# A change to a kernel

A Trainium2 kernel in Tile. Each change is traced through the code before it is run; then its result is given, and at the end why.

## The inputs

From the reference program:

~~~python
D_MODEL = 1024
BATCH = 1
SEQ = 512
DEPTH = 1
DEC_BATCH = 1
DEC_SEQ = 512
PAST_LEN = 128
PLE_DIM = 256
M_HEADS = 4
M_QK = 128
M_V = 256
M_CHUNK = 64
M_CONV = 5
A_HEADS = 8
A_NOPE = 128
A_ROPE = 64
A_V = 128
Q_LORA = 256
KV_LORA = 256
ROPE_THETA = 10000.0
Q_BLOCK = 128
D_FF = -(-(8 * D_MODEL) // (3 * 256)) * 256
EPS = 1e-6
M_QK_W = 2 * M_HEADS * M_QK
M_V_W = M_HEADS * M_V
M_GATE_W = 4 * M_HEADS
MERGE_W = 2 * D_MODEL
IN_SIZES = (M_QK_W, M_V_W, M_V_W, M_GATE_W, Q_LORA, KV_LORA, A_ROPE, MERGE_W)
IN_W = M_QK_W + 2 * M_V_W + M_GATE_W + Q_LORA + KV_LORA + A_ROPE + MERGE_W
kernel_name = "hybrid_mlstm_mla_encoder"
_drawn_inputs = setup_inputs
def setup_inputs(seed: int = 0) -> dict:
    key = jax.random.key(seed)
    ks = jax.random.split(key, 32)
    def nrm(k, shape, scale):
        return jax.random.normal(k, shape, jnp.float32) * scale
    def gain(k, shape):
        return 1.0 + 0.05 * jax.random.normal(k, shape, jnp.float32)
    i_bias = nrm(ks[10], (DEPTH, 2 * M_HEADS), 0.1)
    f_bias = 3.0 + nrm(ks[11], (DEPTH, 2 * M_HEADS), 0.5)
    return {
        "x_prompt": nrm(ks[0], (BATCH, SEQ, D_MODEL), 1.0),
        "x_sample": nrm(ks[1], (DEC_BATCH, DEC_SEQ, D_MODEL), 1.0),
        "p_prompt": nrm(ks[2], (DEPTH, BATCH, SEQ, PLE_DIM), 1.0),
        "p_sample": nrm(ks[3], (DEPTH, DEC_BATCH, DEC_SEQ, PLE_DIM), 1.0),
        "g_mix": gain(ks[4], (DEPTH, D_MODEL)),
        "w_in": nrm(ks[5], (DEPTH, D_MODEL, IN_W), D_MODEL ** -0.5),
        "b_gate": jnp.concatenate([i_bias, f_bias], axis=-1),
        "conv_w": nrm(ks[6], (DEPTH, M_CONV, M_QK_W), M_CONV ** -0.5),
        "g_mhead": gain(ks[7], (DEPTH, M_V_W)),
        "w_mo": nrm(ks[8], (DEPTH, M_V_W, D_MODEL), M_V_W ** -0.5),
        "g_q": gain(ks[9], (DEPTH, Q_LORA)),
        "w_uq": nrm(ks[12], (DEPTH, Q_LORA, A_HEADS * (A_NOPE + A_ROPE)), Q_LORA ** -0.5),
        "g_kv": gain(ks[13], (DEPTH, KV_LORA)),
        "w_ukv": nrm(ks[14], (DEPTH, KV_LORA, A_HEADS * (A_NOPE + A_V)), KV_LORA ** -0.5),
        "w_ao": nrm(ks[15], (DEPTH, A_HEADS * A_V, D_MODEL), (A_HEADS * A_V) ** -0.5),
        "w_out": nrm(ks[16], (DEPTH, D_MODEL, D_MODEL), D_MODEL ** -0.5),
        "g_ffn": gain(ks[17], (DEPTH, D_MODEL)),
        "w_gate": nrm(ks[18], (DEPTH, D_MODEL, D_FF), D_MODEL ** -0.5),
        "w_up": nrm(ks[19], (DEPTH, D_MODEL, D_FF), D_MODEL ** -0.5),
        "w_down": nrm(ks[20], (DEPTH, D_FF, D_MODEL), D_FF ** -0.5),
        "w_ple": nrm(ks[21], (DEPTH, PLE_DIM, D_MODEL), PLE_DIM ** -0.5),
        "w_ple_gate": nrm(ks[22], (DEPTH, D_MODEL, D_MODEL), D_MODEL ** -0.5),
        "g_final": gain(ks[23], (D_MODEL,)),
    }
def setup_inputs(seed=0):
    import zlib
    import numpy as np
    out = dict(_drawn_inputs(seed))
    spreads = {}
    factors = {'g_mhead': 17.293, 'g_q': 8.0, 'g_kv': 8.0, 'g_ffn': 6.006}
    for name, (base, spread) in spreads.items():
        noise = np.random.default_rng([zlib.crc32(name.encode()), seed]).standard_normal(out[name].shape)
        drawn = base * np.exp(spread * noise) if base else spread * noise
        out[name] = __import__('jax').numpy.asarray(drawn.astype(out[name].dtype))
    for name, factor in factors.items():
        out[name] = (out[name] * factor).astype(out[name].dtype)
    return out
~~~

## The kernel

This version passes the check below. Parts that the changes do not touch are left out, as marked.

~~~python
from contextlib import ExitStack
import concourse.bass as bass
import concourse.tile as tile
from concourse import mybir
from concourse._compat import with_exitstack
F32 = mybir.dt.float32
F32R = mybir.dt.float32r
I32 = mybir.dt.int32
AF = mybir.ActivationFunctionType
ALU = mybir.AluOpType
PSUM = bass.MemoryType.PSUM
DRAM = bass.MemoryType.DRAM
P = 128
T = 512
NB = T // P
G = 2
D = 1024
KD = D // P
# ... lines 19 to 26 left out
COLS = dict(
# ... lines 28 to 37 left out
for _i in range(2):
    W8[f"cq{_i}"] = 25 + _i
# ... lines 40 to 54 left out
def encoder_kernel(ctx: ExitStack, tc: tile.TileContext, a):
# ... lines 56 to 69 left out
    V, S, E, GP = (Engine(e) for e in (nc.vector, nc.scalar, nc.tensor, nc.gpsimd))
    cp = ctx.enter_context(tc.tile_pool(name="const", bufs=1))
    sm = ctx.enter_context(tc.tile_pool(name="sm", bufs=1))
    dr = ctx.enter_context(tc.tile_pool(name="dr", bufs=1, space=DRAM))
    ids = [0]
    def nm(s):
        ids[0] += 1
        return f"{s}_{ids[0]}"
    class Slots:
        def __init__(self, name, side=None, **bufs):
            self.ctx = ExitStack()
            self.pool = self.ctx.enter_context(tc.tile_pool(name=name, bufs=1, side=side, reuse_waits="tile"))
            self.bufs = bufs
        def __call__(self, tag, n, dt=F32, shape=(P, T)):
            return self.pool.tile(list(shape), dt, name=nm(n), tag=tag, bufs=self.bufs[tag])
        def close(self):
            self.ctx.close()
    WP = Slots("WP", wst=2, whi=2, wlo=2)
    EV = Slots("EV", ch=2, bk=2)
    class Banks:
        def __init__(self, name, bufs, tags):
            self.ctx = ExitStack()
            self.pool = self.ctx.enter_context(tc.tile_pool(name=name, bufs=1, space=PSUM, reuse_waits="tile"))
            self.bufs = bufs
            self.tags = {n: t for t, ns in tags.items() for n in ns.split()}
        def __call__(self, n):
            t = self.tags[n]
            return self.pool.tile([P, T], F32, name=nm(n), tag=t, bufs=self.bufs[t])
    pb = [None]
    def banks(name, bufs, **tags):
        if pb[0]:
            pb[0].ctx.close()
        pb[0] = Banks(name, bufs, tags) if name else None
    def bank(n="mm"):
        return pb[0](n)
    banks("P1", dict(mm=3, sc=2, tp=2, bc=1), mm="mm", sc="sT nm", tp="ssc tpc vtp ht", bc="rbc")
# ... lines 106 to 117 left out
    S.activation(out=first, in_=one, func=AF.Copy, scale=one)
    rcol = [cp.tile([P, 2 * NB], F32, name=f"rcol{g}") for g in range(G)]
    hg = cp.tile([P, 8], F32, name="hg")
    V.tensor_scalar(out=hg, in0=cols[:, 24:32], scalar1=0.5, scalar2=None, op0=ALU.mult)
# ... lines 122 to 140 left out
        whi, wlo = w
        bk = bank(bn)[:, tok]
# ... lines 143 to 153 left out
    def rsqrt(src, n, scale):
        w = 8 if n <= 8 else 32
        def tl(k, dt=F32, bufs=2):
            return sm.tile([P, w], dt, name=nm(k), tag=f"{k}{w}", bufs=1 if w != 8 or k in ("ri", "ru", "rv") else bufs)[:, :n]
        v = tl("rv") if w == 8 else src
        V.tensor_scalar(out=v, in0=src, scalar1=scale, scalar2=EPS, op0=ALU.mult, op1=ALU.add)
        sh = tl("ri", I32)
        V.tensor_scalar(out=sh, in0=v.bitcast(I32), scalar1=1, scalar2=None, op0=ALU.logical_shift_right)
        y0 = tl("ry", I32) if w == 8 else sh
        V.tensor_scalar(out=y0, in0=sh, scalar1=-1, scalar2=MAGIC, op0=ALU.mult, op1=ALU.add)
        y = y0.bitcast(F32)
        t = tl("rt")
        V.tensor_tensor(out=t, in0=y, in1=y, op=ALU.mult)
        V.tensor_tensor(out=t, in0=t, in1=v, op=ALU.mult)
        t2 = tl("ru")
        V.scalar_tensor_tensor(out=t2, in0=t, scalar=-10.0 / 3, in1=t, op0=ALU.add, op1=ALU.mult)
        y1 = tl("rx") if w == 8 else y
        V.scalar_tensor_tensor(out=y1, in0=t2, scalar=5.0, in1=y, op0=ALU.add, op1=ALU.mult)
        t = tl("rt")
        V.tensor_tensor(out=t, in0=y1, in1=y1, op=ALU.mult)
        V.scalar_tensor_tensor(out=t, in0=t, scalar=-27.0 / 1024, in1=v, op0=ALU.mult, op1=ALU.mult)
        y2 = tl("rw") if w == 8 else t2
        V.scalar_tensor_tensor(out=y2, in0=t, scalar=0.5625, in1=y1, op0=ALU.add, op1=ALU.mult)
        return y2
    def sumsq(pc, sqs, b0=0, nb=NB):
        for i in range(nb):
            for k, q in enumerate(sqs):
                E.matmul(
                    pc[:, 2 * i : 2 * i + 2], q[:, (b0 + i) * P : (b0 + i + 1) * P], ones[:, 0:2],
                    start=k == 0, stop=k == len(sqs) - 1,
                )
    def spread(r, diag, b0=0, nb=NB):
        rh = sm.tile([P, 8], F32R, name=nm("rh"), tag="rh", bufs=2)[:, 0 : 2 * nb]
        V.tensor_copy(out=rh, in_=r)
        rl = sm.tile([P, 8], F32, name=nm("rl"), tag="rl", bufs=2)[:, 0 : 2 * nb]
        V.tensor_tensor(out=rl, in0=r, in1=rh.bitcast(F32), op=ALU.subtract)
        bc = bank("rbc")[:, b0 * P : (b0 + nb) * P]
# ... lines 191 to 200 left out
    def spread_f32(r, b0=0, nb=NB, bn="rbc"):
        bc = bank(bn)
        for i in range(nb):
            E.matmul(
                bc[:, (b0 + i) * P : (b0 + i + 1) * P], r[:, 2 * i : 2 * i + 1].to_broadcast([P, P]), ident,
                start=True, stop=True,
            )
        return bc[:, b0 * P : (b0 + nb) * P]
    def rstd_bank(sqs, n, sl, keep=None, b0=0, nb=NB):
        pc = bank("ssc")
        sumsq(pc, sqs, b0, nb)
# ... lines 212 to 214 left out
        return spread(r, lambda: sl("tr", "diag", F32R), b0, nb)
    class SumSq:
        def __init__(self, sl, tag):
            self.sl, self.tag, self.sq = sl, tag, []
        def add(self, src, keep=False, tok=slice(0, T)):
            q = self.sl(self.tag, "sq")
            S.activation(out=q[:, tok], in_=src[:, tok], func=AF.Square)
            if self.sq and not keep:
                V.tensor_tensor(out=self.sq[0][:, tok], in0=self.sq[0][:, tok], in1=q[:, tok], op=ALU.add)
            else:
                self.sq.append(q)
        def rstd_bank(self, n, b0=0, nb=NB):
            return rstd_bank(self.sq, n, self.sl, None, b0, nb)
    def gsplit(src, gcol, sl, tag, n):
        hi = sl(tag, n + "h", F32R)
        S.activation(out=hi, in_=src, func=AF.Copy, scale=gcol)
        lo = sl(tag, n + "l", F32R)
        V.scalar_tensor_tensor(out=lo, in0=src, scalar=gcol, in1=hi.bitcast(F32), op0=ALU.mult, op1=ALU.subtract)
# ... lines 233 to 235 left out
    MC = Slots("MC", b1=2)
# ... lines 237 to 249 left out
    def raw(bk, sl=LAT):
# ... lines 251 to 256 left out
    wst, wq = (WP("wst", "wst", F32, (P, 1024)) for _ in range(2))
# ... lines 258 to 322 left out
    def hproj(w, g, out, bk=None):
        V.tensor_tensor(out=out, in0=rs1[g], in1=proj1(w, h[g]) if bk is None else bk, op=ALU.mult)
# ... lines 325 to 330 left out
        V.tensor_tensor(out=s, in0=early["gate", g], in1=rs1[g], op=ALU.mult)
        S.activation(out=s, in_=s, func=AF.Identity, bias=col("b_gate"))
# ... lines 333 to 358 left out
    V.scalar_tensor_tensor(out=u, in0=lf, scalar=-1.0, in1=lf, op0=ALU.mult, op1=ALU.min)
    S.activation(out=u, in_=u, func=AF.Exp)
    V.tensor_scalar(out=z, in0=u, scalar1=2.0, scalar2=None, op0=ALU.add)
    V.reciprocal(out=z, in_=z)
    V.tensor_tensor(out=z, in0=u, in1=z, op=ALU.mult)
    V.tensor_tensor(out=u, in0=z, in1=z, op=ALU.mult)
    V.tensor_scalar(out=q, in0=u, scalar1=1.0 / 17, scalar2=None, op0=ALU.mult)
    for n in (15, 13, 11, 9, 7, 5, 3):
        V.scalar_tensor_tensor(out=q, in0=q, scalar=1.0 / n, in1=u, op0=ALU.add, op1=ALU.mult)
    V.scalar_tensor_tensor(out=q, in0=q, scalar=1.0, in1=z, op0=ALU.add, op1=ALU.mult)
    V.tensor_scalar(out=lf, in0=lf, scalar1=0.0, scalar2=None, op0=ALU.min)
    V.scalar_tensor_tensor(out=lf, in0=q, scalar=-2.0, in1=lf, op0=ALU.mult, op1=ALU.add)
# ... lines 371 to 378 left out
        V.tensor_copy(out=dst[0:32], in_=src[0:32])
        V.tensor_copy(out=dst[32:64], in_=src[32:64, ::-1])
# ... lines 381 to 388 left out
    V.tensor_tensor_scan(out=b, data0=rmask, data1=rf, initial=0.0, op0=ALU.mult, op1=ALU.add)
    A = [row(f"A{d}") for d in range(NB)]
    V.tensor_tensor(out=A[0], in0=ri, in1=b, op=ALU.subtract)
    M = row("M")
    mprev = sm.tile([64, 4], F32, name="mprev")
# ... lines 394 to 414 left out
    V.tensor_tensor(out=em, in0=b, in1=M, op=ALU.add)
    S.activation(out=em, in_=em, func=AF.Exp, scale=-1.0)
    V.tensor_scalar(out=M, in0=M, scalar1=-1.0, scalar2=None, op0=ALU.mult)
# ... lines 418 to 435 left out
    def mlstm_proj(hd):
        qk = [[None, None] for _ in range(G)]
        for qi, nme in enumerate(["q", "k"]):
            w = w8(f"{nme}{hd}")
            ch = 4 * qi + hd
            for g in range(G):
# ... lines 442 to 444 left out
                S.activation(out=acc, in_=bk, func=AF.Copy, scale=cw[2])
# ... lines 446 to 451 left out
                S.activation(out=bk, in_=acc, func=AF.Tanh, scale=0.5)
# ... lines 453 to 456 left out
        for g in range(G):
# ... lines 458 to 471 left out
            for i in range(NB):
# ... lines 473 to 475 left out
                S.activation(out=hi_, in_=src, func=AF.Copy, scale=sc)
# ... lines 477 to 481 left out
        for g in range(G):
            (qh, ql), (kh, kl) = qk[g]
            st = []
            for j in range(NB):
# ... lines 486 to 491 left out
                S.activation(out=s, in_=bk, func=AF.Copy, scale=0.25 * P**-0.5)
# ... lines 493 to 495 left out
        for c in range(2):
            w = w8(f"o{2 * hd + c}")
            for g in range(G):
                to[g][c] = hproj(w, g, M1("to", "to"))
                S.activation(out=to[g][c], in_=to[g][c], func=AF.Tanh, scale=0.5)
                hc = hg[:, 2 * hd + c : 2 * hd + c + 1]
                S.activation(out=to[g][c], in_=to[g][c], func=AF.Identity, scale=hc, bias=hc)
        mst[hd] = (sts, va, to)
    def mlstm_chain(hd, g):
# ... lines 505 to 507 left out
        ssq = sm.tile([P, NB], F32, name=nm("ssm"), tag="ssm", bufs=2)
        dn = sm.tile([P, 2 * NB], F32, name=nm("dn"), tag="dn", bufs=2)
        rc = sm.tile([P, 2 * NB], F32, name=nm("rc"), tag="rc", bufs=2)
        for d in range(2):
            rw = 32 * d + 4 * g + hd
            b0 = EV("bk", "b0")
            nc.sync.dma_start(b0, nmd[rw : rw + 1].to_broadcast([P, T]))
            b1 = MC("b1", "b1")
            GP.tensor_tensor(
                out=b1.rearrange("p (a b) -> p a b", a=NB), in0=b0.rearrange("p (a b) -> p a b", a=NB),
# ... lines 518 to 523 left out
            for j in range(NB):
                blocks = range(j, NB) if d == 0 else range(0, j + 1)
                for n, i in enumerate(blocks):
                    src = b1 if i == j else b0
# ... lines 528 to 538 left out
            for i in range(NB):
                js = list(range(0, i + 1)) if d == 0 else list(range(i, NB))
                bk = bank("nm")[:, 0:258]
# ... lines 542 to 556 left out
                V.reciprocal(out=rc[:, e : e + 1], in_=dn[:, e : e + 1])
                if d == 0:
                    S.activation(out=hm[:, i, :], in_=bk[:, 0:256], func=AF.Copy, scale=rc[:, e : e + 1])
                else:
                    V.scalar_tensor_tensor(
                        out=hm[:, i, :], in0=bk[:, 0:256], scalar=rc[:, e : e + 1], in1=hm[:, i, :],
# ... lines 563 to 575 left out
    def lat_norms():
        pairs = [(n, gn, g) for n, gn in (("ckv", "g_kv"), ("cq", "g_q")) for g in range(G)]
# ... lines 578 to 584 left out
        ro = sm.tile([P, 32], F32, name="ro")
# ... lines 586 to 590 left out
        for j, (n, gn, g) in enumerate(pairs):
            c = slice(8 * j, 8 * j + 8)
            V.scalar_tensor_tensor(
                out=r[:, c], in0=r[:, c], scalar=SCALE if n == "cq" else 1.0, in1=rcol[g], op0=ALU.mult, op1=ALU.mult
# ... lines 595 to 609 left out
    def merge_gate(name, dst, c):
        w = w8(f"{name}{c}")
        for g in range(G):
            t = hproj(w, g, EV("bk", "tg"))
            S.activation(out=t, in_=t, func=AF.Tanh, scale=0.5)
# ... lines 615 to 621 left out
    banks("P2", dict(pj=2, sc=3, tp=2, av=1), pj="mm pj", sc="sc", tp="pt", av="av")
# ... lines 623 to 625 left out
    for n in ("cq", "ckv"):
# ... lines 627 to 649 left out
    nc.sync.dma_start(cos, a["cos"])
    sin = Q.pool.tile([P, T], F32, name="sin")
    nc.sync.dma_start(sin, a["sin"])
    def rope_steps(t, s):
        for i in range(2):
            f, o = slice(64 * i, 64 * i + 64), slice(64 - 64 * i, 128 - 64 * i)
            yield V.tensor_tensor(out=s[o], in0=t[f], in1=sin[f], op=ALU.mult)
        yield V.tensor_tensor(out=t, in0=t, in1=cos, op=ALU.mult)
        yield V.tensor_tensor(out=t, in0=t, in1=s, op=ALU.add)
    kst = []
    for g in range(G):
        gs = AX("rt", "gs")
        for i in range(4):
            nc.sync.dma_start(gs[32 * i : 32 * i + 32], gsd[g][32 * (i // 2) : 32 * (i // 2) + 32])
        for _ in rope_steps(gs, AX("rt", "rs")):
            pass
        kh = Q.pool.tile([P, T], F32R, name=f"kh{g}")
        kl = Q.pool.tile([P, T], F32R, name=f"kl{g}")
        S.copy(kh, gs)
        lo_of(kl, gs, kh)
        kst.append((kh, kl))
    halves_ = [(hd, g) for hd in range(AH) for g in range(G)]
    NU = len(halves_)
    was, wload, qn, kn, vn, vts, rots, rsteps, qst, att = ({} for _ in range(10))
    def wa_load(hd):
        wload[hd] = WP("wst", "wst", F32, (P, 1024))
        nc.sync.dma_start(wload[hd][:, 0:768], a["wa"][hd])
    QK, RO = slice(256, 768), slice(0, 256)
    def wa_hi(hd, c):
        if hd not in was:
            was[hd] = [WP(n, n, F32R, (P, 1024)) for n in ("whi", "wlo")]
        S.copy(was[hd][0][:, c], wload[hd][:, c])
    def wa_lo(hd, c):
        hi, lo = was[hd]
        lo_of(lo[:, c], wload[hd][:, c], hi[:, c])
    def wa_split(hd, c):
        wa_hi(hd, c)
        wa_lo(hd, c)
    def rot_proj(m, g):
        t, w = AX("rt", "rp"), AX("rt", "rs")
        S.copy(t, proj1(was[max(2 * m - 1, 0)], lat["cq"][g], 2, 0, "pj"))
        rots[m, g] = (t, w)
        rsteps[m, g] = rope_steps(t, w)
    def rot(m, g, n):
        for _ in range(n):
            next(rsteps[m, g])
    def rot_hi(m, g):
        t, w = rots[m, g]
        S.copy(w.bitcast(F32R), t)
    def rot_lo(m, g):
        t, w = rots[m, g]
        V.tensor_tensor(out=t.bitcast(F32R), in0=t, in1=w, op=ALU.subtract)
    def rot_put(m, g):
        t, w = rots[m, g]
        qst[m, g] = [Q("qst", "qs", F32R) for _ in range(2)]
        for i, st in enumerate(qst[m, g]):
            for b in range(4):
                f = 32 * i + 64 * (b // 2)
                nc.sync.dma_start(st.bitcast(F32)[32 * b : 32 * b + 32], (w, t)[b % 2][f : f + 32])
    def proj_hi(to, u, n, off):
        hd, g = halves_[u]
        bk = proj1(was[hd], lat[n][g], 2, off, "pj")
        hi = Q("qkv", "qh", F32R)
        S.copy(hi, bk)
        to[u] = (hi, Q("qkv", "ql", F32R), bk)
    def proj_lo(to, u):
        hi, lo, bk = to[u]
        lo_of(lo, bk, hi)
    def v_load(u):
        hd, g = halves_[u]
        vt = vts[u] = Q("vt", "avt")
        c = hd % 4 * P
        nc.sync.dma_start(vt.rearrange("p (a b) -> p a b", a=NB), vd[g][hd // 4].rearrange("a p c -> p a c")[:, :, c : c + P])
    def v_split(u):
        vn[u] = [Q("qkv", n, F32R) for n in ("vh", "vl")]
        S.copy(vn[u][0], vts[u])
        lo_of(vn[u][1], vts[u], vn[u][0], V if u == NU - 1 else GP)
    def score(u, i):
        hd, g = halves_[u]
        if i == 0:
# ... lines 730 to 736 stand in the diff
        bk = x["bk"][i] = bank("sc")
        E.matmul(bk, qn[u][0][:, c], kn[u][0], start=True, stop=False)
        E.matmul(bk, qn[u][0][:, c], kn[u][1], start=False, stop=False)
        E.matmul(bk, q2[:, c], kst[g][0], start=False, stop=False)
        E.matmul(bk, q2[:, c], kst[g][1], start=False, stop=False)
        E.matmul(bk, qn[u][1][:, c], kn[u][0], start=False, stop=True)
        V.tensor_reduce(out=x["mx"][:, i : i + 1], in_=bk, axis=mybir.AxisListType.X, op=ALU.max, negate=True)
    def expo(u, i):
        x = att[u]
        p = x["p"][i] = Q("p", "p")
        S.activation(
            out=p, in_=x["bk"][i], func=AF.Exp, bias=x["mx"][:, i : i + 1], accum_out=x["den"][:, i : i + 1]
        )
# ... lines 750 to 756 stand in the diff
            x["ph"] = Q("ph", "aph", F32R, (P, NB, T))
            x["pl"] = Q("pl", "apl", F32R, (P, NB, T))
        tp = bank("pt")
        for j in range(NB):
            E.transpose(tp[:, j * P : (j + 1) * P], x["p"][i][:, j * P : (j + 1) * P], ident)
        x["tp"][i] = tp.rearrange("p (a b) -> p a b", a=NB)
        S.copy(x["ph"][:, :, i * P : (i + 1) * P], x["tp"][i])
    def turn_lo(u, i):
        x, c = att[u], slice(i * P, (i + 1) * P)
        lo_of(x["pl"][:, :, c], x["tp"][i], x["ph"][:, :, c])
    def sums_row(u):
        hd, g = halves_[u]
        x = att[u]
        tp = bank("pt")
        E.transpose(tp[0:NB, 0:P], x["rc"], ident)
        rb = x["rb"] = Q("rb", "rb")
        S.copy(rb[0:NB, 0:P], tp[0:NB, 0:P])
        GP.dma_start(rsd[g][hd], rb[0:NB, 0:P])
        GP.dma_start(rb, rsd[g][hd].rearrange("a p -> (a p)")[None, :].to_broadcast([P, T]))
    def weigh(u):
        x, (vh, vl) = att[u], vn[u]
        ob = x["ob"] = bank("av")
        for j in range(NB):
            c = slice(j * P, (j + 1) * P)
            E.matmul(ob, vh[:, c], x["ph"][:, j], start=j == 0, stop=False)
            E.matmul(ob, vl[:, c], x["ph"][:, j], start=False, stop=False)
        for j in range(NB):
            E.matmul(ob, vh[:, j * P : (j + 1) * P], x["pl"][:, j], start=False, stop=j == NB - 1)
    def weighed(u):
        hd, g = halves_[u]
        x = att[u]
        o = EV("ch", "oz")
        if u >= EVEN:
            S.copy(o, x["ob"])
        else:
            V.tensor_tensor(out=o, in0=x["ob"], in1=x["rb"], op=ALU.mult)
        GP.dma_start(ozd[g][hd], o)
    def load(src, sl=EV, tag="bk", n="ld"):
        t = sl(tag, n)
        nc.sync.dma_start(t, src)
        return t
    late = {}
    NAMES = ("P1", "P2", "P7", "P6", "P5", "Q4", "P3")
    def op(name, n, dt):
        return (H if name in ("P1", "P2", "P7", "P6") else late["OP"])("h", n, dt)
    class Ops:
        def __init__(self, raw, tmp, sums):
            self.raw, self.tmp, self.sums = raw, tmp, sums
            self.r, self.t, self.x = {}, {}, {}
        def get(self, n, k):
            if (n, k) not in self.r:
                self.r[n, k] = self.raw({"a": 0, "b": 1, "c": 0, "d": 1}[n], k + 4 * (n in "cd"))
            return self.r[n, k]
        def part(self, name, k):
            if name in ("P1", "P2", "P3"):
                return self.get({"P1": "a", "P2": "c", "P3": "d"}[name], k)
            add = self.sums(name).tensor_tensor
            if name == "P7":
                t = self.t[k] = self.tmp() or self.get("b", k)
                add(out=t, in0=self.get("b", k), in1=self.get("d", k), op=ALU.subtract)
            elif name == "P6":
                t = self.t[k]
                add(out=t, in0=t, in1=self.get("a", k), op=ALU.subtract)
            elif name == "P5":
                t = self.get("a", k)
                add(out=t, in0=t, in1=self.get("b", k), op=ALU.subtract)
            elif k in self.t:
                t = self.t[k]
                add(out=t, in0=t, in1=self.get("c", k), op=ALU.add)
            else:
                t = self.get("c", k)
                add(out=t, in0=t, in1=self.get("a", k), op=ALU.subtract)
                add(out=t, in0=t, in1=self.get("d", k), op=ALU.subtract)
            return t
        def need(self, name, ks=range(4)):
            x = self.x.setdefault(name, [])
            for k in ks:
                if len(x) == k:
                    src = self.part(name, k)
                    hi = op(name, "xh", F32R)
# ... lines 837 to 851 left out
    class Seven:
# ... lines 853 to 863 left out
        def weights(self, name):
# ... lines 865 to 867 left out
            elif name == "P2":
                src = a12
            elif name == "P7":
# ... lines 871 to 873 left out
            elif name == "P6":
                self.adds.tensor_tensor(out=a11, in0=a11, in1=a21, op=ALU.add)
                src = a11
            elif name == "P5":
                src = a21
            elif name == "Q4":
# ... lines 880 to 884 left out
        def product(self, name):
# ... lines 886 to 890 left out
            b, first = {"P1": ("b1", 1), "P6": ("b1", 0), "P5": ("b1", 0), "P3": ("b1", 0), "P2": ("b0", 1),
                        "P7": ("b2", 1), "Q4": ("b2", 0)}[name]
# ... lines 893 to 895 left out
            sk = dict(skip_group_check=True)
# ... lines 897 to 903 left out
    def chain(quads, head=False, look=4):
# ... lines 905 to 909 left out
            len(quads) - 3: ("P6", "+P1", "P5", "+P2", "Q4", "P3"),
            len(quads) - 2: ("P6", "P7", "P5", "+P1", "Q4", "P3"),
            len(quads) - 1: ("P6", "P7", "P5", "P2", "Q4", "P3"),
        }
        for i in range(1 if head else 0, len(quads)):
            for n in ends.get(i, full):
                if n[0] != "+":
                    order.append((i, n))
                elif i + 1 < len(quads):
                    order.append((i + 1, n[1:]))
        made = {}
        def make(i):
            if i not in made:
                made[i] = quads[i][1]()
        for at, (q, n) in enumerate(order):
            for i, m in order[at : at + look + 1]:
                quads[i][0].need(m)
            for i, _ in order[at : at + 2]:
                make(i)
            made[q].product(n)
    def outputs(put):
        keep = {}
        def out(name, bk):
            if name in ("P1", "P6", "P5"):
                t = late["OP"]("ev", "u")
                S.copy(t, bk["b1"])
                keep[name] = t
            if name in ("P2", "P5", "Q4"):
                t = keep[{"P2": "P1", "P5": "P5", "Q4": "P6"}[name]]
                b = bk["b0" if name == "P2" else "b2"]
                V.tensor_tensor(out=t, in0=b, in1=t, op=ALU.add if name == "P2" else ALU.subtract)
                put({"P2": (0, 0), "P5": (1, 1), "Q4": (1, 0)}[name], t)
            if name == "P3":
                put((0, 1), bk["b1"])
        return out
    evn = [0]
    def ev4(n):
        evn[0] += 1
        return EV(("ch", "bk")[evn[0] % 2], n)
    def load4(src):
        t = ev4("ld")
        nc.sync.dma_start(t, src)
        return t
    stage = [(H, "rs"), (H, "rs"), (EV, "bk"), (EV, "bk")]
    raws = [0]
    def hraw(g, k):
        raws[0] += 1
        return load(hzd[g][k], *stage[raws[0] % 4])
    hops = Ops(hraw, None, lambda n: V)
    hops.tmp = lambda: None
    z1d = [[dr.tile([P, T], F32, name=f"z1d{g}_{c}") for c in range(KD)] for g in range(G)]
    def put_z(c):
        def put(at, t):
            cc, g = c + 4 * at[0], at[1]
            m = load4(tmd[g][cc])
            V.scalar_tensor_tensor(out=m, in0=m, scalar=1.0, in1=t, op0=ALU.add, op1=ALU.mult)
            nc.sync.dma_start(z1d[g][cc], m)
        return put
    def pair(kind, c, ops, put):
        e = V if (kind, c) in (("mo", 0), ("mo", 3), ("ao", 0)) else GP
        srcs = [a["w8"][W8[f"{kind}{i}"]] for i in (c, c + 4)]
        return ops, lambda: Seven(srcs, 4, ops, outputs(put), e)
    wa_load(0)
    wa_split(0, RO)
    wa_split(0, QK)
    for g in range(G):
        rot_proj(0, g)
    for to, n, off in ((kn, "ckv", 512), (qn, "cq", 256)):
        proj_hi(to, 0, n, off)
        proj_lo(to, 0)
    for g in range(G):
        rot(0, g, 4)
        rot_hi(0, g)
        rot_lo(0, g)
        rot_put(0, g)
    for _ in range(BULK[1]):
        merge_gate(*bulk.pop(0))
    was.clear()
    v_proj(0)
    wa_load(0)
# ... lines 990 to 996 stand in the diff
    def hop_hi(n, src):
        hi, lo = op(n, "xh", F32R), op(n, "xl", F32R)
        S.copy(hi, src)
        hops.x.setdefault(n, []).append((hi, lo))
        hlo[n] = (lo, src, hi)
    def hop_lo(n):
        lo_of(*hlo[n])
    hop_load(0)
    v_load(0)
    pinned[0] = True
    for u in range(NU + 1):
        now, then, nxt, last = u < NU, u > 0, u + 1 < NU, u == NU - 1
        m, r = u // 4, u % 4
        more = m < 3
        todo_ = {}
        def fill(slot):
            for f, *args in todo_.get(slot, ()):
                f(*args)
        if now and r == 0:
            p7 = [None]
            def p7_sum():
                p7[0] = hops.part("P7", m)
            todo_ = {
                "a": [(p7_sum,)],
                "mid": [(hop_hi, "P1", hops.part("P1", m)), (hop_hi, "P2", hops.part("P2", m))],
                "d": [(hop_lo, "P1")],
                "e": [(hop_lo, "P2")],
                "late": [(lambda: hop_hi("P7", p7[0]),)],
                "f": [(hop_lo, "P7")],
            }
            if more:
                todo_["mid"].insert(0, (wa_hi, 2 * m + 1, RO))
                todo_["d"].insert(0, (wa_lo, 2 * m + 1, RO))
                todo_["end"] = [(rot_proj, m + 1, 0)]
                if m == 0:
                    todo_["late"].append((wa_hi, 1, QK))
                    todo_["f"].append((wa_lo, 1, QK))
        if more and r == 1:
            todo_ = {
                "a": [(rot, m + 1, 0, 1)],
                "b": [(rot, m + 1, 0, 1)],
                "c": [(rot, m + 1, 0, 1)],
                "d": [(rot, m + 1, 0, 1)],
                "late": [(rot_hi, m + 1, 0), (wa_hi, 2 * m + 2, QK)],
                "f": [(wa_lo, 2 * m + 2, QK)],
                "end": [(rot_proj, m + 1, 1)],
            }
        if more and r == 2:
            todo_ = {
                "a": [(rot_lo, m + 1, 0)],
                "b": [(rot, m + 1, 1, 1)],
                "c": [(rot, m + 1, 1, 1)],
                "d": [(rot, m + 1, 1, 2)],
# ... lines 1050 to 1056 stand in the diff
            def p6_lo():
                hop_lo("P6")
                if m < 3:
                    hop_load(m + 1)
            todo_ = {"a": [(p6_sum,)], "mid": [(lambda: hop_hi("P6", p6[0]),)], "d": [(p6_lo,)]}
            if more:
                todo_["b"] = [(rot_lo, m + 1, 1)]
                todo_["late"] = [(wa_hi, 2 * m + 3, QK)]
# ... lines 1065 to 1071 stand in the diff
        if then:
            odd(u - 1, 3)
        fill("a")
        if now:
            expo(u, 0)
            score(u, 1)
        if nxt and more and r in (0, 2):
            wa_load(2 * m + 2 + r // 2)
# ... lines 1080 to 1097 stand in the diff
        odd(u, 1)
        fill("mid")
        fill("d")
        if last:
# ... lines 1102 to 1137 stand in the diff
        if u == NU - 2:
            QL.close()
            X2 = Slots("X2", "right", x=16)
    pinned[0] = False
    hops.r, hops.t, hops.sums = {}, {}, lambda n: GP
    hops.raw = lambda g, k: load(hzd[g][k], X2, "x")
# ... lines 1144 to 1150 stand in the diff
            z = load4(z1d[g][cc])
            y = load(tad[g][cc], late["OP"] if c == 0 else X2, "sg" if c == 0 else "x")
            V.scalar_tensor_tensor(out=y, in0=y, scalar=1.0, in1=t, op0=ALU.add, op1=ALU.mult)
            V.tensor_tensor(out=y, in0=y, in1=z, op=ALU.add)
            yr[g][cc] = y
        return put
    oops = Ops(lambda g, k: load(ozd[g][k], X2, "x"), lambda: late["OP"]("ev", "t"), lambda n: V)
    chain(
        [pair("mo", c, hops, put_z(c)) for c in range(4)] + [pair("ao", c, oops, put_y(c)) for c in range(4)],
    )
    y = [[None] * KD for _ in range(G)]
    for g in range(G):
        for k in (0, 4, 1, 5, 2, 6, 3, 7):
            t = yr[g][k]
            hi = H("h", "yh", F32R)
            S.activation(out=hi, in_=t, func=AF.Copy, scale=0.5)
            lo = H("h", "yl", F32R)
            V.scalar_tensor_tensor(out=lo, in0=t, scalar=0.5, in1=hi.bitcast(F32), op0=ALU.mult, op1=ALU.subtract)
            y[g][k] = (hi, lo)
    OP = late["OP"]
    banks("P3", dict(mm=5, tp=1, bc=2), mm="mm", tp="ssc", bc="rbc")
    class Sl:
        def __call__(self, tag, n, dt=F32, shape=(P, T)):
            return OP("ev" if tag in ("ch", "tr") else "h", n, dt, shape)
    sl = Sl()
    x2 = [[None] * KD for _ in range(G)]
    ss = [SumSq(sl, "tr") for _ in range(G)]
    pc, r2, rs2 = {}, {}, {}
    def sums(g, b0=0, nb=NB):
        pc[g] = bank("ssc")
        sumsq(pc[g], ss[g].sq, b0, nb)
    def inv(g, nb=NB):
        r2[g] = rsqrt(pc[g][:, 0 : 2 * nb], 2 * nb, 1.0 / D)
    def hn(g, k):
        t = OP("h", "hn")
        V.scalar_tensor_tensor(out=t, in0=x2[g][k], scalar=col("g_ffn", k), in1=rs2[g], op0=ALU.mult, op1=ALU.mult)
        return t
    h2 = Ops(hn, lambda: OP("ev", "t"), lambda n: V)
    def spread2(g):
        rs2[g] = spread_f32(r2[g])
    def out_proj(g, c, w, mid=None):
        bk = proj1(w, y[g], mid=mid)
        x = load(a[f"x{g}"][c], X2, "x", "x2")
        V.tensor_tensor(out=x, in0=x, in1=bk, op=ALU.add)
        x2[g][c] = x
        ss[g].add(x)
    for c in range(KD):
        out_proj(0, c, w8(f"out{c}"))
    pp, wple = [], []
    w = w8("out0")
    for c in range(KD):
        nxt = w8(f"out{c + 1}") if c < KD - 1 else None
        pinned[0] = c == KD - 1
        out_proj(1, c, w, {0: lambda: sums(0), 1: lambda: spread2(0)}.get(c))
        w = nxt
        if c == 0:
            inv(0)
        if 2 <= c < 6:
            h2.need("P1", [c - 2])
            h2.need("P2", [c - 2])
        if c == 3:
            pp = [[split(load(a[f"p{g}"][k], OP, "ev"), OP, "h", "pl") for k in range(2)] for g in range(G)]
        if c == 5:
            st = [load(a["wple"][i // 2][:, i % 2 * T : i % 2 * T + T], OP, "ev") for i in range(4)]
            wpn[0] = 2
            wple.append(wsplit(st[0]))
    emd = [[dr.tile([P, T], F32, name=f"emd{g}_{c}") for c in range(KD)] for g in range(G)]
    todo = [(c, g) for c in range(KD) for g in range(G)]
    emn = [0]
    def em_tile():
        sl_, tag = ((OP, "sg"), (EV, "ch"), (OP, "sg"), (EV, "bk"))[emn[0] % 4]
        emn[0] += 1
        return sl_(tag, "em")
    def emb(n):
        for _ in range(n):
            c, g = todo.pop(0)
            while len(wple) < min(4, c // 2 + 2):
                i = len(wple)
                wple.append(wsplit(st[i]))
            t = em_tile()
# ... lines 1231 to 1247 left out
    banks("PF", dict(b0=2, b1=3, b2=2, sp=1), b0="b0", b1="b1", b2="b2", sp="sp")
# ... lines 1249 to 1254 left out
    def gate_up(f1, f2):
# ... lines 1256 to 1260 left out
        def up(at, t):
# ... lines 1262 to 1264 left out
            if len(ac) == 4:
# ... lines 1266 to 1271 left out
                for n, t_ in zip(NAMES, (a_, c_, t3, t2, t1, t4, d_)):
                    actd[f1, n] = dr.tile([P, T], F32, name=nm("actd"))
# ... lines 1274 to 1291 left out
    def add_to(c1, c2):
        def put(to, b, op=ALU.add):
            V.tensor_tensor(out=to, in0=to, in1=b, op=op)
        def out(name, bk):
            if name == "P1":
                put(x2[0][c1], bk["b1"])
            elif name == "P2":
                put(x2[0][c1], bk["b0"])
            elif name == "P6":
                put(x2[0][c2], bk["b1"], ALU.subtract)
            elif name == "P5":
                put(x2[1][c2], bk["b1"], ALU.subtract)
                put(x2[1][c2], bk["b2"])
            elif name == "Q4":
                put(x2[0][c2], bk["b2"])
            elif name == "P3":
                put(x2[1][c1], bk["b1"])
# ... lines 1309 to 1330 left out
    banks("P4", dict(mm=5, tp=1, bc=2), mm="mm", tp="ssc", bc="rbc")
# ... lines 1332 to 1341 left out
        bk = bank()[:, tok]
# ... lines 1343 to 1352 left out
    def embed(c, g, bk, tok=slice(0, T), bp=None, keep=False):
        bp = load(emd[g][c], OP, "h") if bp is None else bp
        t, x = sl("h", "pt")[:, tok], x2[g][c][:, tok]
        S.activation(out=t, in_=bk, func=AF.Tanh, scale=0.5)
        V.scalar_tensor_tensor(out=t, in0=t, scalar=1.0, in1=bp[:, tok], op0=ALU.add, op1=ALU.mult)
        V.scalar_tensor_tensor(out=x, in0=t, scalar=0.5, in1=x, op0=ALU.mult, op1=ALU.add)
        ss[g].add(x2[g][c], keep, tok)
    def finish(g, cs, b0=0, nb=NB):
        tok, n = slice(b0 * P, (b0 + nb) * P), nb * P
# ... lines 1362 to 1374 left out
    def scaled(g, cs, b0, nb):
        n = nb * P
        xg = WP("wst", "xg", F32, (P, 1024))[:, 0 : len(cs) * n]
        for i, c in enumerate(cs):
            S.activation(
                out=xg[:, i * n : (i + 1) * n], in_=x2[g][c][:, b0 * P : b0 * P + n], func=AF.Copy,
                scale=col("g_final", c),
            )
        return xg
    def last_out(g, cs, xg, b0, nb):
        n, k = nb * P, len(cs)
        tok = slice(b0 * P, b0 * P + n)
        x3_ = xg.rearrange("p (c t) -> p c t", c=k)
        V.tensor_tensor(out=x3_, in0=x3_, in1=rs2[g][:, None, :].to_broadcast([P, k, n]), op=ALU.mult)
        nc.sync.dma_start(a[f"out{g}"][cs[0] : cs[0] + k][:, :, tok].rearrange("c p t -> p c t"), x3_)
    def spread3(g, b0=0, nb=NB):
        rs2[g] = spread_f32(r2[g], b0, nb)
# ... lines 1392 to 1399 left out
    last, cs = None, list(range(LEAD, KD - 2))
    for s, c in enumerate(cs):
        nxt = halves(c + 1)
        bk = proj2(w, x3[1], mid=(lambda: sums(0)) if s == 0 else (lambda: spread3(0)) if s == 1 else None)
        if s == 0:
            inv(0)
        if last:
            embed(*last)
        if s >= 2:
            finish(0, [2 * s - 4, 2 * s - 3])
        last = (c, 1, bk)
        w = nxt
# ... lines 1412 to 1415 left out
    bk = [proj2(ws[0], x3[1], toks[0])]
    embed(*last)
# ... lines 1418 to 1449 left out
    banks(None, None)
LEAD = 2
# ... lines 1452 to 1455 left out
EVEN = 14
def _layout(inputs):
# ... lines 1458 to 1513 left out
    d = dict(
# ... lines 1515 to 1535 left out
~~~

## The check

Each version is built for the chip and then run in the instruction-level simulator with its race detector on. The run must end, and the outputs must be finite and agree with the reference within bounds. A version can fail by a data race, a semaphore race, a deadlock, NaN or inf, wrong values, a read of memory that it has not written, or a refusal by the build. The simulator fills memory that was never written with NaN and refuses most reads of bytes that still belong to an earlier tile. Tile gives a tile its slot at its first write; tiles of one tag take their slots in the order in which the code first writes them, while other ready work may be reordered; a deadlock over slots is found when the kernel is built.

## Change 1, to the kernel above

~~~diff
--- before.py
+++ after.py
@@ -730,7 +730,7 @@
             att[u] = dict(
                 mx=sm.tile([P, NB], F32, name=nm("mx"), tag="mx", bufs=2),
                 den=sm.tile([P, NB], F32, name=nm("den"), tag="den", bufs=2),
-                rc=sm.tile([P, NB], F32, name=nm("rc4"), tag="rc4", bufs=1),
+                rc=sm.tile([P, NB], F32, name=nm("rc4"), tag="rc4", bufs=2),
                 bk={}, p={}, tp={},
             )
         x, c, q2 = att[u], slice(i * P, (i + 1) * P), qst[hd // 2, g][hd % 2]
@@ -750,7 +750,7 @@
     def even(u, i):
         x = att[u]
         V.reciprocal(out=x["rc"][:, i : i + 1], in_=x["den"][:, i : i + 1])
-        V.tensor_scalar(out=x["p"][i], in0=x["p"][i], scalar1=x["rc"][:, i : i + 1], scalar2=None, op0=ALU.mult)
+        S.activation(out=x["p"][i], in_=x["p"][i], func=AF.Copy, scale=x["rc"][:, i : i + 1])
     def turn(u, i):
         x = att[u]
         if i == 0:
@@ -990,7 +990,7 @@
     wa_split(0, QK)
     v_proj(1)
     wa_load(1)
-    hlo = {}
+    hlo, evened = {}, set()
     def hop_load(k):
         for x in "acbd":
             hops.get(x, k)
@@ -1050,7 +1050,7 @@
                 "late": [(rot_hi, m + 1, 1)],
                 "end": [(rot_put, m + 1, 0)],
             }
-        if now and r == 3:
+        if (more and r == 3) or (m == 3 and r == 1):
             p6 = [None]
             def p6_sum():
                 p6[0] = hops.part("P6", m)
@@ -1065,7 +1065,8 @@
                 todo_["f"] = [(wa_lo, 2 * m + 3, QK)]
                 todo_["end"] = [(rot_put, m + 1, 1)]
         def odd(v, i):
-            if EVEN <= v < NU:
+            if EVEN <= v < NU and (v, i) not in evened:
+                evened.add((v, i))
                 even(v, i)
         if now:
             score(u, 0)
@@ -1080,18 +1081,17 @@
         fill("b")
         if then:
             turn(u - 1, 3)
+        odd(u, 0)
         if now:
             expo(u, 1)
         if then:
             if u - 1 < EVEN:
                 V.reciprocal(out=att[u - 1]["rc"], in_=att[u - 1]["den"])
             turn_lo(u - 1, 3)
-        odd(u, 0)
         fill("c")
         if nxt:
             proj_hi(kn, u + 1, "ckv", 512)
             proj_lo(kn, u + 1)
-        if nxt:
             v_load(u + 1)
         if then and u - 1 < EVEN:
             sums_row(u - 1)
@@ -1102,36 +1102,41 @@
             score(u, 2)
         if then:
             weigh(u - 1)
-        if now:
+        if last:
+            expo(u, 2)
+            weighed(u - 1)
+            v_split(u)
+            score(u, 3)
+            odd(u, 2)
+            for i in range(NB - 1):
+                turn(u, i)
+                if i == 0:
+                    expo(u, 3)
+                    odd(u, 3)
+                turn_lo(u, i)
+        elif now:
             v_split(u)
             turn(u, 0)
-            if last:
-                expo(u, 2)
             turn_lo(u, 0)
-            score(u, 3 if last else 2)
+            score(u, 2)
             turn(u, 1)
-            expo(u, 3 if last else 2)
+            expo(u, 2)
             turn_lo(u, 1)
-        if last:
+            odd(u, 2)
+            fill("e")
+            proj_hi(qn, u + 1, "cq", 256)
+            fill("late")
+            score(u, 3)
+            proj_lo(qn, u + 1)
+            turn(u, 2)
+            expo(u, 3)
+            turn_lo(u, 2)
+            if then:
+                weighed(u - 1)
+            fill("f")
+            fill("end")
+        else:
             weighed(u - 1)
-        odd(u, 2)
-        fill("e")
-        if nxt:
-            proj_hi(qn, u + 1, "cq", 256)
-        fill("late")
-        if now and not last:
-            score(u, 3)
-        if nxt:
-            proj_lo(qn, u + 1)
-        if now:
-            turn(u, 2)
-            if not last:
-                expo(u, 3)
-            turn_lo(u, 2)
-        if then and not last:
-            weighed(u - 1)
-        fill("f")
-        fill("end")
         if u == 12:
             AX.close()
             WX = Slots("WX", "right", wst=2, s3=2, wp=1)
@@ -1144,7 +1149,7 @@
     Q.close()
     late["OP"] = Slots("OP", h=24, sg=4, ev=8)
     yr = [[None] * KD for _ in range(G)]
-    banks("PF", dict(b0=2, b1=3, b2=2, sp=1), b0="b0", b1="b1", b2="b2", sp="sp")
+    banks("PF", dict(b1=3, b0=2, b2=2, sp=1), b0="b0", b1="b1", b2="b2", sp="sp")
     def put_y(c):
         def put(at, t):
             cc, g = c + 4 * at[0], at[1]
~~~

### Trace

1. Hunks in order.
 - `rc4` in `sm` goes from 1 slot to 2, 16 data bytes per partition each.
 - `even` scales `p` in place on ScalarE instead of VectorE.
 - A set `evened` is created.
 - The P6 block of group m=3 moves from u=15 to u=13.
 - `odd` runs each (v, i) once.
 - `odd(u, 0)` moves ahead of `expo(u, 1)` and ahead of the reciprocal of `att[u - 1]["rc"]`; `v_load` joins the preceding `if nxt`.
 - The tail of the body becomes three branches: last, `elif now`, else. It touches tags `p`, `qkv`, `ph`, `ch` and banks `sc`, `pt`, `av`.
 - The dict of `banks("PF", ...)` lists `b1` first.

2. `rc4`. NU is 8·2 = 16 and EVEN is 14. For u < 14 the tile's first write is `V.reciprocal(out=att[u - 1]["rc"], ...)` in the following trip; for 14 and 15 it is `even(u, 0)`.
 At u=13 rc(12) is written and `sums_row(12)` transposes it. At u=14 `odd(14, 0)` now writes rc(14) before rc(13), so the first-write order is 11, 12, 14, 13, 15.
 Can rc(14) occupy the slot that rc(13) needs? With one slot it would: rc(14) stays live until `even(14, 3)` at u=15, while `weighed(13)` at u=14 needs rc(13) through `rb`. With two slots rc(14) takes that of rc(11), and rc(13) takes that of rc(12), whose last reader is the transpose of u=13.
 rc(15) takes a slot whose last reader is either `sums_row(13)` or `even(14, 3)`, both issued earlier. The second slot is what closes this. Growth is one small tile.

3. ScalarE in `even`. `S.activation(out=x["p"][i], in_=x["p"][i], func=AF.Copy, scale=x["rc"][:, i : i + 1])` takes an fp32 SBUF input and output and a [P,1] fp32 pointer scale. The Trainium skill's ScalarE page has ACTIVATE compute func(scale·in + bias) in fp32 with per-partition pointer operands, so the form is legal and gives the same product.
 Who writes `rc` column i first? `V.reciprocal` in the preceding line, from the `den` column that `expo(u, i)` accumulated. Both are tile accesses, so the ACT to DVE to ACT edges are generated. `p` is read and written at the same addresses element by element, without a shifted overlap.

4. Is each row of units 14 and 15 scaled exactly once, between its `expo` and its `turn`?
 - u=14: `expo(14,0)`, `odd(14,0)`, `expo(14,1)`, `odd(14,1)`, `turn(14,0)`, `turn(14,1)`, `expo(14,2)`, `odd(14,2)`, `turn(14,2)`, `expo(14,3)`. At u=15 `odd(14,3)` comes before `turn(14,3)`.
 - u=15: `odd(15,0)` follows `expo(15,0)`, and `odd(15,1)` follows `expo(15,1)`. In the last branch come `expo(15,2)`, `odd(15,2)`, `turn(15,0)`, `expo(15,3)`, `odd(15,3)`, then `turn(15,1)` and `turn(15,2)`.
 - u=16: `odd(15, 3)` is called again, but (15,3) is in `evened`, so no second scaling. `turn(15,3)` follows.
 Calls with v=16 fail `v < NU`. All eight rows are scaled once.

5. P6 at m=3. The condition holds at u=3, 7, 11 and 13, so `hops.x["P6"]` still gets four entries.
 `part("P6", 3)` reads `self.t[3]`, set by `p7_sum` in slot "a" of u=12, and overwrites it. The last reader of the P7 value is `hop_lo("P7")` in slot "f" of u=12, issued before u=13, so the write follows that read by a tracked edge.
 The operand `a` comes from `hop_load(3)`, issued by `p6_lo` at u=11, and no later load takes its slot before u=13.
 Does another block at u=13 overwrite `todo_`? The other r=1 block demands `more`, which is False at m=3. `p6_lo` skips its load for m=3. The order of `op` tiles stays P1, P2, P7, P6.
 At u=15 `todo_` is empty, so leaving out "e", "late", "f" and "end" there drops nothing.

6. The tail for 0..14. `elif now` implies `nxt`, and the sequence `v_split`, turn 0, score 2, turn 1, expo 2, odd 2, "e", `proj_hi`, "late", score 3, `proj_lo`, turn 2, expo 3, `weighed`, "f", "end" matches the old one. At u=0 `weighed` is guarded by `then`. At u=16 the else runs `weighed(15)` after `weigh(15)`. Nothing is lost.

7. Slots of `p` at u=15. The count of tag `p` is in left-out lines. `expo(15,2)` now comes before `turn(15,0)`, so rows 0, 1 and 2 may be live together, where the old order had two.
 Would two slots be a cycle? `expo(15,2)` would then wait for the transposes of `turn(15,0)`. These need `even(15,0)`, issued earlier on ACT, and a `pt` bank. Ahead of them on TensorE stand `weigh(14)` and `score(15,3)`; the latter takes the `sc` bank that `expo(15,0)` freed. None of these needs `expo(15,2)`.
 `expo(15,3)` would wait for `turn(15,1)`, whose `pt` bank is that of `turn(14,3)`, released by `turn_lo(14,3)` earlier in the trip. Even if VectorE holds `turn_lo(15,0)` behind the reciprocal of row 3, `turn(15,1)` does not need it. Two slots only cost time; three only wait less.

8. PSUM and other tags at u=15. `sc` has 3 banks: scores 0, 1, 2, then 3 in the bank of 0, whose reader `expo(15,0)` is already issued. `pt` has 2: turn 2 reuses the bank of turn 0 after `turn_lo(15,0)`, issued before it.
 `av` has one bank: `weighed(14)` copies it out before `weigh(15)` at u=16. The Trainium skill warns that two engines on one bank and quadrant collide; these same-bank accesses are within one tile or across its release, and are ordered.
 `ph(15)` is first written in `turn(15,0)`, after `weigh(14)` read `ph(14)`. The vh/vl pair is written by `v_split(15)`, still after `weigh(14)`, from `vts[15]` loaded at u=14.

9. `banks("PF", ...)`. The counts are the same, 2+3+2+1 = 8 banks, and the printed `Banks` only looks counts up by tag. Reordering a dict changes no lookup.

10. Forecast. The riskiest new access is the early write of rc(14) by `odd(14, 0)` ahead of rc(13); `bufs=2` closes it. The early `expo(15,2)` and `expo(15,3)` are closed because the turns that free their slots do not depend on them. The double call for row 3 is closed by `evened`. No printed line leads to a fault, so a pass is expected; what remains is the left-out slot count and the small growth of `sm`.

Verdict before the run: it passes the check (chance of passing: 88 in 100).

### Result

The version passed the check.

## Why change 1 passed

A near version deadlocked:

~~~text
DeadlockException: Deadlock detected!
Tile wst_1562_8731 (needed by I-8732, InstDMACopy from kernel.py::859) is waiting for a slot of tag 'wst' of pool 'WP' (bufs=2); all of that tag's slots are held by wst_1490_8433, wst_1533_8571.
Tile wst_1561_8729 (needed by I-8730, InstDMACopy from kernel.py::859) is waiting for a slot of tag 'wst' of pool 'WX' (bufs=2); all of that tag's slots are held by wst_1491_8435, wst_1534_8573.
Tile wp_1554_8670 (needed by I-8671, InstTensorCopy from kernel.py::849) is waiting for a slot of tag 'wp' of pool 'WX' (bufs=1); all of that tag's slots are held by wp_1515_8515.
[cut]
~~~

From that version to this one:

~~~diff
--- before.py
+++ after.py
@@ -731,5 +731,5 @@
                 mx=sm.tile([P, NB], F32, name=nm("mx"), tag="mx", bufs=2),
                 den=sm.tile([P, NB], F32, name=nm("den"), tag="den", bufs=2),
-                rc=sm.tile([P, NB], F32, name=nm("rc4"), tag="rc4", bufs=1),
+                rc=sm.tile([P, NB], F32, name=nm("rc4"), tag="rc4", bufs=2),
                 bk={}, p={}, tp={},
             )
~~~

The place most easily broken is tag `rc4`. With the change, `odd(u, 0)` stands before `V.reciprocal(out=att[u - 1]["rc"], ...)`. At u=14 `even(14, 0)` therefore makes the first write of rc(14) before the first write of rc(13). Tile gives slots in that order.

With `bufs=1`, rc(14) would take the only slot and hold it until `even(14, 3)` at u=15. rc(13) could not be written, so `sums_row(13)` and the `tensor_tensor` with `x["rb"]` in `weighed(13)` could not run. The transpose in `sums_row(13)` also makes the first write of a `pt` tile ahead of those of `turn(14, 0)` and the turns after it, so these turns wait for rc(13) too. If tag `p` has three slots or fewer (its count is left out), `expo(14, 3)` then waits for a slot that those turns must free, and `even(14, 3)` never runs. `bufs=2` lets rc(14) and rc(13) live together; at most two are live at once.

The near version differs in that one line and deadlocked. The printed part of its message names only waits for `wst` (pools `WP` and `WX`) and `wp`, weight tiles of the later products; the rest is cut and no `rc4` tile appears. These are likely downstream of the held `rc4` slot: the weight tiles cannot be released while the work ahead of them is stuck. Since the only differing line is the `rc4` count, the cause is pinned by the difference, the route to `wst` is not.

On a chip. No chip run of this version is shown, and a pass in the simulator leaves that open.

The trace in hindsight. The forecast was right. Step 2 decided it: it asked whether one slot would make rc(14) occupy what rc(13) needs, and closed that with `bufs=2`. Recounted, the first-write order 11, 12, 14, 13, 15 holds, rc(14) takes the slot of rc(11), and rc(13) that of rc(12). The counts of eight scaled rows, four P6 entries and eight banks also hold. Step 7 rested on the left-out slot count of `p` and argued both cases; step 5 rested partly on the left-out slot count of tag `rs` in `H`, into which `hop_load` puts operand `a`, and step 2 took `sm` growth as small without a total. The pass settles these doubts for the build and simulator.

To carry over. When a change moves a tile's first write ahead of an older unit's first write under the same Tile tag, list the new first-write order and count how many of those tiles must be live together against `bufs`.
